# A change to a kernel

A Trainium2 kernel in raw Bass. Each change is traced through the code before it is run; then its result is given, and at the end why.

## The inputs

From the reference program:

~~~python
D_MODEL = 1024
BATCH = 1
SEQ = 256
DEPTH = 1
HEAD_DIM = 64
D_MIX = D_MODEL
MOBA_HEADS = (D_MIX // 2) // HEAD_DIM
NSA_HEADS = (D_MIX // 2) // HEAD_DIM
NSA_KV_GROUPS = 2
MOBA_BLOCK = 256
MOBA_TOPK = 3
MOBA_QCHUNK = 32
NSA_CMP_LEN = 32
NSA_CMP_STRIDE = 16
NSA_CMP_HIDDEN = 256
NSA_SLC_BLOCK = 64
NSA_SLC_TOPN = 16
NSA_WINDOW = 512
NSA_QCHUNK = 64
NSA_N_GATES = 3
REL_BUCKETS = 32
REL_MAX_EXACT = REL_BUCKETS // 2
REL_MAX_DIST = 128
N_BIAS_HEADS = MOBA_HEADS + NSA_HEADS
D_FF = 2816
RMS_EPS = 1e-6
PROJ_SIZES = (MOBA_HEADS * HEAD_DIM,) * 3 + (NSA_HEADS * HEAD_DIM,) + (NSA_KV_GROUPS * HEAD_DIM,) * 6 + (NSA_HEADS * NSA_N_GATES,)
D_IN_PROJ = sum(PROJ_SIZES)
PROJ_SPLITS = tuple(int(s) for s in np.cumsum(PROJ_SIZES)[:-1])
MIX_WIDTH = D_MODEL
PLE_DIM = 256
DA_WIDTH = MIX_WIDTH // 2
DA_HEADS = 4
DA_V_DIM = DA_WIDTH // DA_HEADS
DA_HEAD_DIM = DA_V_DIM // 2
ROT_DIM = DA_HEAD_DIM // 4
ROPE_THETA = 500000.0
Q_BLOCK = 128
HG_HEADS = 4
CHUNK = 64
def setup_inputs(seed=0):
    out = dict(first_inputs(seed))
    for name, value in second_inputs(seed + 1).items():
        if name != "x":
            out[name + "_2"] = value
    return out
def setup_inputs(seed=0):
    import zlib
    import numpy as np
    out = dict(_drawn_inputs(seed))
    spreads = {}
    factors = {'cmp_pos_k': 3.38,
     'lam_q1_2': 6.765,
     'lam_k1_2': 5.739,
     'lam_q2_2': 174.272,
     'hg_lb_gamma_2': 3.766,
     'hg_norm_g_2': 2.847,
     'ffn_conv_b_2': 6.377,
     'norm_ple_g_2': 21.254,
     'lam_k2_2': 64.0,
     'da_subln_g_2': 3.359,
     'norm_ffn_g_2': 2.862}
    for name, (base, spread) in spreads.items():
        noise = np.random.default_rng([zlib.crc32(name.encode()), seed]).standard_normal(out[name].shape)
        drawn = base * np.exp(spread * noise) if base else spread * noise
        out[name] = jnp.asarray(drawn.astype(out[name].dtype))
    for name, factor in factors.items():
        out[name] = (out[name] * factor).astype(out[name].dtype)
    return out
~~~

## The kernel

This version passes the check below. Parts that the changes do not touch are left out, as marked.

~~~python
import math
from contextlib import ExitStack
import numpy as np
import concourse.bass as bass
from concourse import mybir
F32 = mybir.dt.float32
F32R = mybir.dt.float32r
BF16 = mybir.dt.bfloat16
I32 = mybir.dt.int32
ALU = mybir.AluOpType
ACT = mybir.ActivationFunctionType
AX = mybir.AxisListType
P = 128
S = 256
M = S // P
D = 1024
KT = D // P
DFF = 2816
HID = 256
STEPS = DFF // HID
HD = 64
UNIT = 1024
RING = 6
# ... lines 24 to 33 left out
U_KW = U_FFN1 + 6 * STEPS
U_KC = U_KW + 4
U_QB = U_KC + 4
# ... lines 37 to 40 left out
U_VA = U_KA + 4
U_OUT1 = U_VA + 4
U_FFN2 = U_OUT1 + 8
U_IN2 = U_FFN2 + 6 * STEPS
U_OUT2 = U_IN2 + 32
# ... lines 46 to 59 left out
REV = 384
# ... lines 61 to 81 left out
def program(nc, t, out):
    ctx = ExitStack()
    with ctx:
# ... lines 85 to 87 left out
        def sem(name):
            if name not in sems:
                sems[name] = ctx.enter_context(nc.semaphore(name))
            return sems[name]
# ... lines 92 to 98 left out
        hhi = sb("h_hi", 2 * S, F32R)
        hlo = sb("h_lo", 2 * S, F32R)
        sg = sb("sg", 2 * HID)
        hb = sb("hb", M * 2 * HID)
# ... lines 103 to 111 left out
        bank = [ctx.enter_context(nc.psum_tensor(f"bank{i}", [P, 512], F32)) for i in range(8)]
        def av(off, shape, p0=0, np_=P, tensor=arena, row=ARENA):
            n = 1
            for s_ in shape:
                n *= s_
            dims, step = [], n
            for s_ in shape:
                step //= s_
                dims.append([step, s_])
            return bass.AP(tensor=tensor[:].tensor, offset=p0 * row + off, ap=[[row, np_]] + dims)
# ... lines 122 to 151 left out
        VBD = a1.take(512)
        CS = a1.take(240)
        CE = a1.take(240)
        CET = a1.take(256)
# ... lines 156 to 181 left out
        SS, MS, RSTD = 0, 2, 4
        NM, DEN, RC, CF = 8, 160, 208, 256
        GATES = 32
        RST8, LB, OML, LBT, LAM, LAMT = 304, 308, 316, 324, 340, 344
        COS, SIN, TRIG = 352, 368, 384
        DNM, DDEN, DRC, CW = 0, 448, 464, 496
        QSS, QMS, QR = 80, 96, 112
        CMX, CDEN, CRC, CCF = 80, 96, 112, 128
        def sm(off, n=1, p0=0, np_=P):
            return small[p0:p0 + np_, off:off + n]
# ... lines 192 to 199 left out
        def fills_at(s_):
            return s_ < 10 and s_ % 2 == 0
# ... lines 202 to 216 left out
        BLOCK1_COLS = {U_KW: 2560, U_KC: 2048, U_QB: 1536, U_QA: 0, U_KA: 512, U_VA: 1024}
# ... lines 218 to 223 stand in the diff
        def halves_of(tensor, row, off, h):
            return raw_ap(tensor, row, off, [[2 * h, 64 // h], [1, h]])
        def grown(base, pr, h):
            return raw_ap(arena, ARENA, base + pr * 512, [[1024 + h, 2], [2 * h, 256 // h], [1, h]])
        def growth(pr, h, keys):
            tensor, row, off = T_AT[h]
            nb = 1024 // h
            if keys:
# ... lines 232 to 238 stand in the diff
        def _(sp):
# ... lines 240 to 341 left out
        def _(pe):
# ... lines 343 to 348 left out
            def k_unit(slot, j, banks, w=512):
                wh = whi[:, slot * UNIT:(slot + 1) * UNIT].rearrange("p (k n) -> p k n", k=2)
                wl = wlo[:, slot * UNIT:(slot + 1) * UNIT].rearrange("p (k n) -> p k n", k=2)
                for m in range(M):
                    for kk in range(2):
                        k = 2 * j + kk
# ... lines 355 to 361 stand in the diff
                            pe.wait_ge(sem("xlo_done"), ready + 2 * m + j // 2 + 1)
# ... lines 363 to 367 left out
                        for kk in range(2):
                            k = 2 * j + kk
                            last = three(bank[banks[m]][:, 0:w], xT(xhi, k, m), xT(xlo, k, m),
                                         wh[:, kk, 0:w], wl[:, kk, 0:w], k == 0, k == KT - 1)
                        if m == M - 1:
# ... lines 373 to 378 stand in the diff
                wh = whi[:, slot * UNIT:(slot + 1) * UNIT]
                wl = wlo[:, slot * UNIT:(slot + 1) * UNIT]
                for m in range(M):
                    for n in range(2):
                        a = slice(kt * S + m * P, kt * S + (m + 1) * P)
                        c = slice(n * 512, (n + 1) * 512)
                        mm = three(bank[2 + 2 * m + n][:, :], hhi[:, a], hlo[:, a], wh[:, c], wl[:, c],
                                   first, stop)
# ... lines 387 to 397 stand in the diff
                                   wlo[:, o:o + 512], False, b == 1)
                    if ch < 3:
                        mm.then_inc(sem("acc_full"), 1)
                    else:
# ... lines 402 to 408 stand in the diff
                        for m in range(M):
                            src = hb[:, m * 512 + g * HID + kt * P:m * 512 + g * HID + (kt + 1) * P]
                            mm = pe.transpose(bank[6 + g][:, kt * S + m * P:kt * S + (m + 1) * P], src, ident)
                mm.then_inc(sem("t_full"), 1)
            def ffn(f, base, conv=False):
                n0 = STEPS * f
                def gate_up(i):
                    for j in range(4):
                        pe.wait_ge(sem("lo_done"), i * 6 + (base + 4 + j - 6 + 1))
                        if j == 0:
                            pe.wait_ge(sem("h_done"), i * 2 + 2 * n0)
                        k_unit((base + 4 + j) % RING, j, (0, 1))
                        if j == 0:
# ... lines 422 to 446 stand in the diff
                    ready(c)
# ... lines 448 to 454 left out
            def norm_chunk(n, c):
# ... lines 456 to 466 left out
            def kblock(u, banks, w=512, between=None):
                for j in range(4):
                    pe.wait_ge(sem("lo_done"), u + j + 1)
                    k_unit((u + j) % RING, j, banks, w)
                    if between:
                        between(j)
            def tgroup(g, src):
# ... lines 474 to 479 stand in the diff
                mm.then_inc(sem("tg_full"), 1)
# ... lines 481 to 490 left out
                          start=True, stop=True).then_inc(sem("rev_full"), 1)
# ... lines 492 to 511 stand in the diff
                if not fill:
# ... lines 513 to 516 left out
                if j == 0:
                    free01(3 + b)
# ... lines 519 to 523 left out
            for s_, base in ((0, U_CK), (1, U_CV)):
                pe.wait_ge(sem("z_done"), s_ + 1)
                for j in range(4):
                    u = base + j
                    pe.wait_ge(sem("lo_done"), u + 1)
                    for kk in range(4):
# ... lines 530 to 532 left out
                        last = three(bank[4 + s_][0:30, 0:256], hhi[:, zs], hlo[:, zs],
                                     whi[:, c:c + 256], wlo[:, c:c + 256], k == 0, k == 15)
                    last.then_inc(sem("w_used"), 1)
# ... lines 536 to 560 left out
            pe.wait_ge(sem("tg_done"), 6)
# ... lines 562 to 569 left out
            filler()
            filler()
            pe.wait_ge(sem("ce_done"), 1)
            for m in range(M):
                mm = pe.transpose(bank[6][0:120, m * P:(m + 1) * P], av(CE + m * 120, [120]), ident)
# ... lines 575 to 587 stand in the diff
                    pe.wait_ge(sem("tg_done"), 10)
# ... lines 589 to 627 left out
            def out_proj(base, nxt):
                kblock(base, (2, 4))
                def between(m, j):
# ... lines 631 to 637 stand in the diff
                pe.wait_ge(sem("rot_done") if p >= 4 else sem("pk_done"), 6 * (p - 3) if p >= 4 else 2 * (p + 1))
                if g >= 2:
                    pe.wait_ge(sem(f"t2_done{g % 2}"), g // 2)
                for q in range(2):
                    for m in range(M):
                        src = av(STG2 + STG2_AT[p] * 1024 + m * 512 + (2 * (g % 2) + q) * P, [P])
                        mm = pe.transpose(bank[2 + g % 2][:, q * S + m * P:q * S + (m + 1) * P], src, ident)
                mm.then_inc(sem("t2_full"), 1)
            def level(n):
# ... lines 647 to 652 stand in the diff
                elif L == 1:
                    pe.wait_ge(sem("hq_init"), 1)
                else:
                    pe.wait_ge(sem("grown_dve"), 2 * (L - 2) + pr + 1)
                    if pr == 1:
                        pe.wait_ge(sem("grown_pool"), L - 1)
                if L >= 2:
                    pe.wait_ge(sem("at_done"), 2 * (L - 2) + pr + 1)
# ... lines 661 to 678 left out
                        mm = pe.matmul(b[:, c:c + P], k, q, start=True, stop=True)
# ... lines 680 to 694 stand in the diff
            level(17)
# ... lines 696 to 710 left out
            def da_out(h):
                pe.wait_ge(sem("dw_done"), 2 * h + 2)
                if h == 0:
                    pe.wait_ge(sem("pk_done"), 16)
# ... lines 715 to 742 left out
            norm_turn(0, xg, o_ready2, sem("ot_full"), sem("olo_done"), 4)
# ... lines 744 to 749 stand in the diff
                    mm = pe.transpose(bank[0][:, k * S + m * P:k * S + (m + 1) * P],
# ... lines 751 to 761 left out
        def _(act):
            def split(v):
                if v >= UNITS:
                    return
                slot = v % RING
                act.wait_ge(sem(f"landed{slot}"), 32 * (v // RING + 1))
                if v >= RING:
                    act.wait_ge(sem("w_used"), v - RING + 1)
                act.activation(whi[:, slot * UNIT:(slot + 1) * UNIT], raw[:, slot * UNIT:(slot + 1) * UNIT],
                               ACT.Copy).then_inc(sem("hi_done"), 1)
            def split_step(base, i, j):
# ... lines 773 to 775 left out
                act.wait_ge(sem("w_used"), i * 6 + (v0 - RING + 1))
                act.activation(whi[:, slot * UNIT:(slot + 1) * UNIT], raw[:, slot * UNIT:(slot + 1) * UNIT],
                               ACT.Copy).then_inc(sem("hi_done"), 1)
            def norm_hi(n, chunks=range(4)):
                for c in chunks:
                    act.wait_ge(sem("xg_done"), 4 * n + c + 1)
                    act.activation(chunk_T(xhi, c), chunk_T(xg, c), ACT.Copy).then_inc(sem("xhi_done"), 1)
            def stats(n, src):
                for m in range(M):
                    if 2 * n + m:
                        act.wait_ge(sem("ss_done"), 2 * n + m)
                    act.activation(junk[:, :], src[:, m * D:(m + 1) * D], ACT.Square,
                                   accum_out=sm(SS + m)).then_inc(sem("ss_done"), 1)
                act.wait_ge(sem("ms_done"), 2 * n + 2)
                act.activation(sm(RSTD, 2), sm(MS, 2), ACT.Sqrt).then_inc(sem("rstd_done"), 1)
                act.wait_ge(sem("rstd_done"), n + 1)
# ... lines 792 to 798 stand in the diff
                    for m in range(M):
                        act.activation(sg[:, m * HID:(m + 1) * HID], bank[m][:, 0:HID], ACT.Silu,
                                       scale=sm(RSTD + m)).then_inc(sem("silu_done"), 1)
                def h_hi(i):
                    act.wait_ge(sem("t_full"), i + n0)
                    act.activation(hhi[:, :], bank[6][:, :], ACT.Copy).then_inc(sem("hhi_done"), 1)
                def conv_mid(i):
                    act.wait_ge(sem("t_full"), i + n0)
                    act.wait_ge(sem("cw_done"), i + 0)
                    for b in range(2):
                        act.activation(cv[:, b * S:(b + 1) * S], bank[6][:, b * S:(b + 1) * S], ACT.Identity,
                                       scale=sm(CW + 2 + b), bias=sm(CW + 6 + b)).then_inc(sem("mid_done"), 1)
                def conv_gelu(i):
                    act.wait_ge(sem("taps_done"), i * 4)
                    act.activation(sg[:, :], cv[:, :], ACT.Gelu).then_inc(sem("gelu_done"), 1)
                def conv_hi(i):
                    act.wait_ge(sem("hm_done"), i + 0)
                    act.activation(hhi[:, :], cv[:, :], ACT.Copy).then_inc(sem("hhi_done"), 1)
                def step(i):
# ... lines 818 to 824 left out
                    else:
                        h_hi(i)
                        split_step(base, i, 1)
                        split_step(base, i, 2)
# ... lines 829 to 846 stand in the diff
            for m in range(M):
                act.wait_ge(sem(f"x_in{m}"), 16)
# ... lines 849 to 857 stand in the diff
# ... lines 858 to 862 left out
            def staged(p, u_end, cols=None):
# ... lines 864 to 875 stand in the diff
                    act.activation(av(STG, [6, 2, HD]), dup(b, 0, 6), ACT.Copy, scale=r).then_inc(sem("pj_done"), 1)
                elif p == 7:
                    act.activation(av(VA, [512]), b[:, :], ACT.Copy, scale=r).then_inc(sem("pj_done"), 1)
                else:
                    act.activation(av(STG, [512]), b[:, :], ACT.Copy, scale=r).then_inc(sem("pj_done"), 1)
# ... lines 881 to 887 stand in the diff
                split(u + 3 + RING)
            for s_, u in ((0, U_CK), (1, U_CV)):
                for j in range(4):
                    split(u + j + RING)
                if s_ == 0:
# ... lines 893 to 898 stand in the diff
            def exp(a):
                for m, (lo_, n) in enumerate(((0, P), (P, S))):
# ... lines 901 to 904 left out
                    act.activation(av(EX + o, [n]), av(SC + o, [n]), ACT.Exp, scale=-1.0,
                                   bias=sm(NM + 2 * (a % 2) + m),
                                   accum_out=sm(DEN + 2 * a + m)).then_inc(sem("exp_done"), 1)
            def pt_copy(a):
                act.wait_ge(sem("pt_full"), a + 1)
                if a >= 2:
                    act.wait_ge(sem("pv_full"), a - 1)
                act.activation(av(PT + (a % 2) * REV, [REV]), bank[6 + a % 2][:, 0:REV], ACT.Copy
                               ).then_inc(sem("pt_done"), 1)
            fill = [(b, u + j, j) for b, u in ((5, U_QA), (6, U_KA), (7, U_VA)) for j in range(4)]
            def filler():
                p, u, j = fill.pop(0)
                if j == 3:
                    staged(p, u + 1)
                split(u + RING)
# ... lines 920 to 922 left out
            for ht in range(2):
                act.activation(av(HIDV + 120 * ht, [2, 4, N_CMP]),
                               raw_ap(bank[7], 512, 30 * ht, [[N_CMP, 2], [0, 4], [1, N_CMP]]),
                               ACT.Copy).then_inc(sem("hidv_done"), 1)
            filler()
            filler()
            filler()
# ... lines 930 to 945 stand in the diff
                act.wait_ge(sem("ot_full"), c + 1)
                act.activation(chunk_T(xhi, c), bank4(6 + c % 2), ACT.Copy).then_inc(sem("ohi_done"), 1)
            def out_proj(base, nrm, st):
# ... lines 949 to 958 stand in the diff
            norm_hi(3)
            for b in range(2):
                split(U_FFN2 + 6 * STEPS - 2 + b + RING)
            stats(3, x)
            act.wait_ge(sem("nx_ready"), 16)
            stats(4, x)
            def staged2(p):
                u_end = U_IN2 + 4 * p + 4
                act.wait_ge(sem("w_used"), u_end)
                if STG2_FREE.get(p, 0):
                    act.wait_ge(sem("t2_full"), STG2_FREE[p])
                if p == 7:
                    for m in range(M):
                        act.activation(av(HGS + 512 * m, [512]), bank[m][:, :], ACT.Silu, scale=sm(RSTD + m)
                                       ).then_inc(sem("pk_done"), 1)
                    return
# ... lines 975 to 981 stand in the diff
                act.wait_ge(sem("t2_full"), g + 1)
                act.activation(av(TA + (1024 if fwd else 0) + (g % 2) * 512, [512]), bank[2 + g % 2][:, :],
                               ACT.Sigmoid).then_inc(sem("sig_done"), 1)
                act.activation(av(HK + (0 if fwd else 1024) + (g % 2) * 512, [512]), bank[2 + g % 2][:, :],
                               ACT.Sigmoid, scale=-1.0).then_inc(sem(f"t2_done{g % 2}"), 1)
            for p in range(8):
                for j in range(4):
# ... lines 989 to 996 stand in the diff
# ... lines 997 to 1002 left out
            for h in range(4):
# ... lines 1004 to 1007 left out
                act.activation(av(DWT, [512]), bank[h % 2][:, :], ACT.Copy).then_inc(sem("dwt_done"), 1)
# ... lines 1009 to 1015 left out
            for c in range(4):
                act.wait_ge(sem("ot_full"), 4 + c + 1)
                act.activation(chunk_T(xhi, c), bank4(6 + c % 2), ACT.Copy).then_inc(sem("ohi_done"), 1)
# ... lines 1019 to 1028 left out
            for n in range(2):
                if n == 0:
                    act.wait_ge(sem("w_used"), U_GATE + 4)
                for m in range(M):
                    if n == 1:
                        act.wait_ge(sem("tile0_full") if m == 0 else sem("w_used"), TILE0_ALL if m == 0 else UNITS)
                    act.activation(av(STG2 + 512 * (2 * n + m), [512]), bank[(0, 6)[n] + m][:, :], ACT.Sigmoid,
                                   scale=sm(RSTD + m)).then_inc(sem("gate_done"), 1)
# ... lines 1037 to 1044 left out
        def _(dve):
            def split(v):
                if v >= UNITS:
                    return
                s_ = slice((v % RING) * UNIT, (v % RING + 1) * UNIT)
                dve.wait_ge(sem("hi_done"), v + 1)
                dve.tensor_tensor(wlo[:, s_], raw[:, s_], whi[:, s_].bitcast(F32), ALU.subtract
                                  ).then_inc(sem("lo_done"), 1)
# ... lines 1053 to 1058 left out
            def scaled(n, gain, c):
                dve.wait_ge(sem("nt_full"), 4 * n + c + 1)
                g = cols_a[:, gain + 4 * (c % 2):gain + 4 * (c % 2) + 4].unsqueeze(2).to_broadcast([P, 4, P])
                dve.tensor_tensor(chunk_T(xg, c), bank4(6 + c % 2), g, ALU.mult).then_inc(sem("xg_done"), 1)
            def norm_x(n, gain, update):
# ... lines 1064 to 1067 left out
                scaled(n, gain, 3)
            def out_proj(base, n, gain):
                update = add_proj(base)
                for j in range(4):
                    split(base + j + RING)
                update(0)
                update(1)
# ... lines 1075 to 1086 stand in the diff
                dve.wait_ge(sem("ms_done"), 2 * n + 1)
                dve.reciprocal(sm(MS, 2), sm(MS, 2)).then_inc(sem("ms_done"), 1)
# ... lines 1089 to 1102 stand in the diff
                                                 ALU.mult, ALU.mult).then_inc(sem("h_done"), 1)
                def h_lo(i):
                    dve.wait_ge(sem("hhi_done"), i + n0)
                    dve.tensor_tensor(hlo[:, :], bank[6][:, :], hhi[:, :].bitcast(F32), ALU.subtract
                                      ).then_inc(sem("hlo_done"), 1)
                def conv_weights(i):
                    dve.wait_ge(sem("hlo_done"), i + (n0 - 1))
# ... lines 1110 to 1123 left out
                def conv_mul(i):
                    dve.wait_ge(sem("gelu_done"), i + 0)
                    dve.tensor_tensor(cv[:, :], sg[:, :], bank[7][:, :], ALU.mult).then_inc(sem("hm_done"), 1)
                def conv_lo(i):
                    dve.wait_ge(sem("hhi_done"), i + n0)
                    dve.tensor_tensor(hlo[:, :], cv[:, :], hhi[:, :].bitcast(F32), ALU.subtract
                                      ).then_inc(sem("hlo_done"), 1)
                def step(i):
# ... lines 1132 to 1139 left out
                    else:
                        split_step(base, i, 0)
                        h_lo(i)
                        split_step(base, i, 1)
                        split_step(base, i, 2)
# ... lines 1145 to 1153 stand in the diff
                with dve.Fori(1, STEPS) as i:
                    step(i)
                if conv:
                    conv_weights(STEPS)
# ... lines 1158 to 1165 stand in the diff
                        dve.wait_ge(sem("acc_full"), 3 * f + c + 1)
                    else:
                        dve.wait_ge(sem("w_used"), base + 6 * STEPS)
                    dve.scalar_tensor_tensor(x_chunk(c), bank[2 + c][:, :], half, x_chunk(c), ALU.mult, ALU.add
                                             ).then_inc(sem("nx_ready"), 1)
                return update
            def add_proj(base):
                def update(c):
                    if c == 1:
                        dve.wait_ge(sem("tile0_full"), TILE0_OUT[base])
                    else:
                        dve.wait_ge(sem("w_used"), base + 4 * (c % 2) + 4)
                    dve.tensor_tensor(x_chunk(c), bank[2 + c][:, :], x_chunk(c), ALU.add
                                      ).then_inc(sem("nx_ready"), 1)
# ... lines 1180 to 1238 left out
            def small_values_end():
# ... lines 1240 to 1250 left out
                dve.tensor_tensor(sm(LAM), sm(LAMT + 1), sm(LAMT), ALU.subtract).then_inc(sem("lamt"), 1)
                chain("lamt", 3)
# ... lines 1253 to 1268 stand in the diff
                elif p == 1:
# ... lines 1270 to 1275 left out
            def tg(g):
                dve.wait_ge(sem("tg_full"), g + 1)
                dve.tensor_copy(av(T_DEST[g], [512]), bank[2 + g % 2][:, :]).then_inc(sem("tg_done"), 1)
            def z(s_):
                dve.wait_ge(sem("tg_done"), 2 + s_)
# ... lines 1281 to 1291 left out
            def filler():
                p, u, j = fill.pop(0)
                if j == 3:
                    staged(p, u + 1)
                split(u + RING)
                if p > 5 and j < 2:
                    tg(6 + 2 * (p - 6) + j)
            for j in range(3):
# ... lines 1300 to 1318 stand in the diff
            split(U_QB + 3 + RING)
# ... lines 1320 to 1374 left out
            def o_out(a):
                dve.wait_ge(sem("pv_full"), a + 1)
                b = bank[6 + a % 2]
                if a < 16:
# ... lines 1379 to 1382 left out
                    for m in range(M):
                        o = xg[:, m * D + 512 + h * HD:m * D + 512 + (h + 1) * HD]
                        last = dve.scalar_tensor_tensor(o, b[:, REV + m * HD:REV + (m + 1) * HD],
                                                        sm(CF + 2 * a + m), o, ALU.mult, ALU.add)
                    last.then_inc(sem("o_done"), 1)
# ... lines 1388 to 1394 left out
            filler()
            filler()
# ... lines 1397 to 1399 left out
            dve.tensor_scalar(sm(CDEN, 16), sm(CDEN, 16), 0.5, None, ALU.max).then_inc(sem("cd"), 1)
# ... lines 1401 to 1427 stand in the diff
                    small_values_end()
            for c in range(4):
                dve.wait_ge(sem("ohi_done"), c + 1)
                dve.tensor_tensor(chunk_T(xlo, c), bank4(6 + c % 2), chunk_T(xhi, c).bitcast(F32), ALU.subtract
                                  ).then_inc(sem("olo_done"), 1)
            out_proj(U_OUT1, 2, R_GAIN + 16)
# ... lines 1434 to 1444 left out
            dve.tensor_copy(sm(RST8, 2), sm(RSTD, 2)).then_inc(sem("rst8_done"), 1)
            rstd(4)
            dve.wait_ge(sem("rst8_done"), 1)
            dve.tensor_tensor(sm(RSTD, 2), sm(RSTD, 2), sm(RST8, 2), ALU.mult).then_inc(sem("rst8_done"), 1)
            dve.wait_ge(sem("rst8_done"), 2)
            dve.tensor_scalar(sm(RST8, 2), sm(RSTD, 2), HD ** -0.5, None, ALU.mult).then_inc(sem("rst8_done"), 1)
            def staged2(p):
                if p == 7:
                    return
                dve.wait_ge(sem("w_used"), U_IN2 + 4 * p + 4)
                if STG2_FREE.get(p, 0):
                    dve.wait_ge(sem("t2_full"), STG2_FREE[p])
# ... lines 1457 to 1463 stand in the diff
                o = {0: QT0, 1: QT0 + 512, 6: DQT, 7: DQT + 512, 8: DKT, 9: DKT + 512}[g]
                dve.tensor_copy(av(o, [512]), bank[2 + g % 2][:, :]).then_inc(sem(f"t2_done{g % 2}"), 1)
            def forget(g):
                z = 0 if g < 4 else 1
                dve.wait_ge(sem("sig_done"), g - 1)
                for q in range(2):
                    hd = 2 * (g % 2) + q
                    o = av(TA + (1024 if z == 0 else 0) + hd * S, [S])
                    dve.tensor_scalar(o, o, sm(OML + 4 * z + hd), sm(LB + 4 * z + hd), ALU.mult, ALU.add
                                      ).then_inc(sem("f_done"), 1)
# ... lines 1474 to 1490 left out
            def level(n):
                L, pr = divmod(n, 2)
# ... lines 1493 to 1495 left out
                if 1 <= L <= 7:
# ... lines 1497 to 1500 left out
                    if L >= 2:
                        dve.wait_ge(sem("grown_dve"), 2 * (L - 2) + pr + 1)
# ... lines 1503 to 1518 left out
                else:
                    dve.tensor_copy(raw_ap(arena, ARENA, AT + pr * 1024 + P, [[512, 2], [P, 2], [1, P]]), data
                                    ).then_inc(sem("at_done"), 1)
            for p in range(8):
                for j in range(4):
# ... lines 1524 to 1534 stand in the diff
            level(16)
# ... lines 1536 to 1677 left out
                pool.wait_ge(sem("pk_done"), 2 * (p + 1))
# ... lines 1679 to 1705 left out
                pool.wait_ge(sem("pk_done"), 15 + m)
# ... lines 1707 to 1738 left out
~~~

## The check

Each version is built for the chip and then run in the instruction-level simulator with its race detector on. The run must end, and the outputs must be finite and agree with the reference within bounds. A version can fail by a data race, a semaphore race, a deadlock, NaN or inf, wrong values, a read of memory that it has not written, or a refusal by the build. The simulator fills memory that was never written with NaN and refuses most reads of bytes that still belong to an earlier tile.

## Change 1, to the kernel above

~~~diff
--- before.py
+++ after.py
@@ -218,6 +218,7 @@
         def x_chunk(c):
             m, n = divmod(c, 2)
             return x[:, m * D + n * 512:m * D + n * 512 + 512]
+        BANKS2 = [(4, 5) if p_ in (1, 3) else (0, 1) for p_ in range(8)]
         T2_FIRST = {0: 0, 1: 2, 2: 4, 4: 6, 5: 8}
         STG2_AT = {0: 0, 1: 1, 2: 0, 4: 1, 5: 0}
         STG2_FREE = {0: 0, 1: 0, 2: 2, 4: 4, 5: 6}
@@ -232,7 +233,7 @@
                 return raw_ap(tensor, row, off + nb + pr * 512 // h + 1, [[-(nb + 1), 2], [2, 256 // h], [0, h]])
             return raw_ap(tensor, row, off + pr * 512 // h + 1, [[nb - 1, 2], [2, 256 // h], [0, h]])
         ROW_LOADS = 11
-        TILE0_OUT, TILE0_ALL = {U_OUT1: 3, U_OUT2: 6}, 8
+        TILE0_FFN, TILE0_OUT, TILE0_ALL = (1, 4, 7), {U_OUT1: 3, U_OUT2: 6}, 8
         NX_BASE = {1: 0, 2: 4, 3: 8, 4: 16, 5: 20}
         block = ctx.enter_context(nc.Block())
         @block.sync
@@ -355,7 +356,7 @@
                         last = three(bank[banks[m]][:, 0:w], xT(xhi, k, m), xT(xlo, k, m),
                                      wh[:, kk, 0:w], wl[:, kk, 0:w], k == 0, k == KT - 1)
                 last.then_inc(sem("w_used"), 1)
-            def tile_passes(u, banks, w=512, ready=None, slots=None, between=None):
+            def tile_passes(u, banks, w=512, ready=None, nrm=None, between=None):
                 for m in range(M):
                     for j in range(4):
                         if ready is not None and j % 2 == 0:
@@ -373,6 +374,8 @@
                             last.then_inc(sem("w_used"), 1)
                         elif j == 3:
                             last.then_inc(sem("tile0_full"), 1)
+                        if nrm is not None and (m, j) == (0, 0):
+                            norm_chunk(nrm, 3)
                         if between:
                             between(m, j)
             def down_unit(slot, kt, first, stop=False):
@@ -387,11 +390,16 @@
                 mm.then_inc(sem("w_used"), 1)
             def down_last(f, base, nxt):
                 u = base + 6 * STEPS - 2
-                pe.wait_ge(sem("hlo_done"), STEPS * (f + 1))
                 pe.wait_ge(sem("lo_done"), u + 2)
+                if f < 2:
+                    pe.wait_ge(sem("hlo_half"), f + 1)
+                else:
+                    pe.wait_ge(sem("hlo_done"), STEPS * (f + 1))
                 for ch in range(4):
                     m, n = divmod(ch, 2)
                     for b in range(2):
+                        if f < 2 and (ch, b) == (0, 1):
+                            pe.wait_ge(sem("hlo_done"), STEPS * (f + 1))
                         o = ((u + b) % RING) * UNIT + n * 512
                         a = slice(b * S + m * P, b * S + (m + 1) * P)
                         mm = three(bank[2 + ch][:, :], hhi[:, a], hlo[:, a], whi[:, o:o + 512],
@@ -402,7 +410,6 @@
                         mm.then_inc(sem("w_used"), 2)
                     if ch >= 1:
                         norm_chunk(nxt, ch - 1)
-                norm_chunk(nxt, 3)
             def turn(f, conv):
                 for g in range(2 if conv else 1):
                     for kt in range(2):
@@ -422,25 +429,27 @@
                             if not (isinstance(i, int) and i == 1 and f == 0):
                                 pe.wait_ge(sem("hlo_done"), i + (n0 - 1))
                             turn(f, conv)
-                def down(i, first=False):
+                def down(i, first=False, last=False):
                     for b in range(2):
                         if b == 0:
                             pe.wait_ge(sem("hlo_done"), i + n0)
                         pe.wait_ge(sem("lo_done"), i * 6 + (base + 4 + 4 + b - 6 + 1))
                         down_unit((base + 8 + b) % RING, b, first and b == 0)
+                        if last and b == 0:
+                            pe.wait_ge(sem("h_done"), 2 * n0 + 2 * STEPS)
+                            turn(f, conv)
                 if f > 0:
                     pe.wait_ge(sem("h_done"), 2 * n0)
-                tile_passes(base, (0, 1), ready=4 * {0: 0, 1: 2, 2: 4}[f])
+                tile_passes(base, (0, 1), ready=(0, 8, 16)[f], nrm=(0, 2, 4)[f])
                 if f == 0:
                     columns()
                 gate_up(1)
                 down(1, first=True)
-                with pe.Fori(2, STEPS) as i:
+                with pe.Fori(2, STEPS - 1) as i:
                     gate_up(i)
                     down(i)
-                pe.wait_ge(sem("h_done"), 2 * n0 + 2 * STEPS)
-                pe.wait_ge(sem("hlo_done"), n0 + STEPS - 1)
-                turn(f, conv)
+                gate_up(STEPS - 1)
+                down(STEPS - 1, last=True)
                 down_last(f, base, (1, 3, 5)[f])
             def norm_turn(nrm, src, ready, full, free, count):
                 for c in range(4):
@@ -474,6 +483,8 @@
                 pe.wait_ge(sem("pj_done"), STG_AFTER[g])
                 if g >= 2:
                     pe.wait_ge(sem("tg_done"), g - 1)
+                if g == 8:
+                    pe.wait_ge(sem("ocmp_done"), 2)
                 for q in range(2):
                     for m in range(M):
                         mm = pe.transpose(bank[2 + g % 2][:, q * S + m * P:q * S + (m + 1) * P], src(m, q), ident)
@@ -492,20 +503,19 @@
             pe.wait_ge(sem("con_in"), 16)
             pe.wait_ge(sem("gain0_in"), 16)
             pe.transpose(bank[4][:, 0:8], rows_a[0:8, :], ident[0:8, 0:8]).then_inc(sem("gain0_full"), 1)
-            for c in range(4):
+            for c in range(3):
                 norm_chunk(0, c)
             ffn(0, U_FFN1)
-            tile_passes(U_KW, (0, 1), 280, ready=4)
+            tile_passes(U_KW, (0, 1), 280, ready=4, nrm=1)
             def stg_tile(m, q):
                 return av(STG + m * 768 + q * P, [P])
             def free01(n):
                 pe.wait_ge(sem("pj_done"), 2 * n)
+            kblock(U_KC, (4, 5), between=lambda j: tgroup(0, stg_tile) if j == 2 else None)
             free01(1)
-            kblock(U_KC, (0, 1), between=lambda j: tgroup(0, stg_tile) if j == 0 else None)
-            free01(2)
             def after_kc(j):
-                if j < 3:
-                    tgroup(1 + j, lambda m, q: stg_tile(m, 2 * j + q))
+                if j >= 1:
+                    tgroup(j, lambda m, q: stg_tile(m, 2 * j - 2 + q))
             kblock(U_QB, (0, 1), between=after_kc)
             fill = list(range(12))
             def filler():
@@ -575,13 +585,12 @@
             mm.then_inc(sem("cmp_full"), 1)
             filler()
             pe.wait_ge(sem("cet_done"), 1)
+            pe.wait_ge(sem("tg_done"), 8)
             for m in range(M):
-                mm = pe.matmul(bank[5 + 2 * m][:, :], av(CET + m * P, [P], 0, 120), av(VBD, [512], 0, 120),
+                mm = pe.matmul(bank[2 + m][:, :], av(CET + m * P, [P], 0, 120), av(VBD, [512], 0, 120),
                                start=True, stop=True)
             mm.then_inc(sem("cmp_full"), 1)
             def scores(a):
-                if a == 0:
-                    pe.wait_ge(sem("ocmp_done"), 2)
                 if a >= 2:
                     pe.wait_ge(sem("ttr_done"), 2 * (a - 1))
                 if a == 16:
@@ -631,7 +640,6 @@
                     if (m, j) in ((0, 2), (1, 0), (1, 1)):
                         norm_chunk(nxt, {(0, 2): 0, (1, 0): 1, (1, 1): 2}[m, j])
                 tile_passes(base + 4, (3, 5), between=between)
-                norm_chunk(nxt, 3)
             out_proj(U_OUT1, 2)
             ffn(1, U_FFN2)
             def tgroup2(g, p):
@@ -647,6 +655,8 @@
                 L, pr = divmod(n, 2)
                 b = bank[4 + 2 * (L % 2) + pr]
                 if L == 0:
+                    if pr == 0:
+                        pe.wait_ge(sem("pk_done"), 8)
                     pe.wait_ge(sem("ksum_done"), 1)
                     pe.wait_ge(sem("t2_done0"), 1)
                     pe.wait_ge(sem("t2_done1"), 1)
@@ -680,15 +690,16 @@
                 mm.then_inc(sem("lv_full"), 1)
             for p in range(8):
                 if p == 0:
-                    tile_passes(U_IN2, (0, 1), ready=12)
+                    tile_passes(U_IN2, (0, 1), ready=12, nrm=3)
                     continue
-                pe.wait_ge(sem("pk_done"), 2 * p)
+                if p >= 2:
+                    pe.wait_ge(sem("pk_done"), 2 * (p if p >= 5 else p - 1))
                 for j in range(4):
                     u = U_IN2 + 4 * p + j
                     pe.wait_ge(sem("lo_done"), u + 1)
-                    k_unit(u % RING, j, (0, 1))
-                    if j < 2 and p - 1 in T2_FIRST:
-                        tgroup2(T2_FIRST[p - 1] + j, p - 1)
+                    k_unit(u % RING, j, BANKS2[p])
+                    if j >= 2 and p - 1 in T2_FIRST:
+                        tgroup2(T2_FIRST[p - 1] + j - 2, p - 1)
                     if p >= 4:
                         level(4 * (p - 4) + j)
             level(16)
@@ -744,6 +755,7 @@
             pe.wait_ge(sem("olo_done"), 8)
             out_proj(U_OUT2, 4)
             ffn(2, U_FFN3, conv=True)
+            norm_chunk(5, 3)
             pe.wait_ge(sem("p_in"), 16 * M)
             for k in range(2):
                 for m in range(M):
@@ -792,7 +804,7 @@
             def ffn(f, base, nrm, conv=False):
                 n0 = STEPS * f
                 def halves(i):
-                    act.wait_ge(sem("w_used"), i * 6 + (base + 2) if not isinstance(i, int) else 6 * i + base + (4 if i == 0 else 2))
+                    act.wait_ge(sem("w_used"), i * 6 + (base + 2))
                     if conv:
                         act.activation(hb[:, 0:512], bank[0][:, :], ACT.Copy, scale=sm(RSTD)).then_inc(sem("h_done"), 1)
                         return
@@ -829,18 +841,32 @@
                     halves(i)
                     for j in range(3, 6):
                         split_step(base, i, j)
+                act.wait_ge(sem("tile0_full"), TILE0_FFN[f])
+                if conv:
+                    act.activation(hb[:, 0:512], bank[0][:, :], ACT.Copy, scale=sm(RSTD)).then_inc(sem("h_done"), 1)
+                else:
+                    act.activation(sg[:, 0:HID], bank[0][:, 0:HID], ACT.Silu, scale=sm(RSTD)).then_inc(sem("silu_done"), 1)
                 for j in range(3):
                     split(base + j + RING)
-                halves(0)
+                if not conv:
+                    act.wait_ge(sem("w_used"), base + 4)
+                    act.activation(sg[:, HID:2 * HID], bank[1][:, 0:HID], ACT.Silu,
+                                   scale=sm(RSTD + 1)).then_inc(sem("silu_done"), 1)
                 split(base + 3 + RING)
                 with act.Fori(1, STEPS) as i:
                     step(i)
                 if conv:
                     conv_mid(STEPS)
                     conv_gelu(STEPS)
+                    act.wait_ge(sem("w_used"), base + 6 * STEPS - 2)
                     conv_hi(STEPS)
-                else:
-                    h_hi(STEPS)
+                    return
+                act.wait_ge(sem("t_full"), n0 + STEPS)
+                for kt in range(2):
+                    if kt:
+                        act.wait_ge(sem("w_used"), base + 6 * STEPS - 2)
+                    act.activation(hhi[:, kt * S:(kt + 1) * S], bank[6][:, kt * S:(kt + 1) * S], ACT.Copy
+                                   ).then_inc(sem("hhi_done" if kt else "hhi_half"), 1)
             norm_hi(0)
             for v in range(RING):
                 split(v)
@@ -849,9 +875,9 @@
             stats(0, x)
             ffn(0, U_FFN1, 0)
             norm_hi(1)
+            stats(1, x)
             for b in range(2):
                 split(U_FFN1 + 6 * STEPS - 2 + b + RING)
-            stats(1, x)
             def small_functions():
                 act.wait_ge(sem("pre_exp"), 1)
                 act.activation(sm(LBT, 16), sm(LBT, 16), ACT.Exp).then_inc(sem("exp_pre"), 1)
@@ -864,12 +890,10 @@
                 if STG_FREE.get(p, 0):
                     act.wait_ge(sem("tg_full"), STG_FREE[p])
                 act.wait_ge(sem("w_used"), u_end)
-                r, b = sm(RSTD), bank[0]
+                r, b = sm(RSTD), bank[4 if p == 1 else 0]
                 if p == 0:
                     act.activation(av(VW, [P]), b[:, 128:256], ACT.Copy, scale=r)
-                    for m in range(M):
-                        act.activation(sm(GATES + 24 * m, 24), bank[m][:, 256:280], ACT.Sigmoid,
-                                       scale=sm(RSTD + m)).then_inc(sem("gates_done"), 1)
+                    act.activation(sm(GATES, 24), b[:, 256:280], ACT.Copy, scale=r).then_inc(sem("gates_raw"), 1)
                     act.activation(av(STG, [2, 2, HD]), dup(b, 0, 2), ACT.Copy, scale=r).then_inc(sem("pj_done"), 1)
                 elif p == 1:
                     act.activation(av(VS, [P]), b[:, 384:512], ACT.Copy, scale=r)
@@ -881,7 +905,7 @@
             for p, u in ((0, U_KW), (1, U_KC), (2, U_QB)):
                 for j in range(3):
                     split(u + j + RING)
-                    if p == 2 and j == 1:
+                    if p == 2 and j == 2:
                         act.wait_ge(sem("zf_done"), 2)
                         act.activation(hhi[:, 0:480], av(Z, [480]), ACT.Copy).then_inc(sem("zhi_done"), 1)
                 staged(p, u + 4)
@@ -893,6 +917,8 @@
                     act.wait_ge(sem("zf_done"), 4)
                     act.wait_ge(sem("w_used"), U_CV)
                     act.activation(hhi[:, 0:480], av(Z + 480, [480]), ACT.Copy).then_inc(sem("zhi_done"), 1)
+                    act.wait_ge(sem("gates_raw"), 2)
+                    act.activation(sm(GATES, 48), sm(GATES, 48), ACT.Sigmoid).then_inc(sem("gates_done"), 1)
                 act.wait_ge(sem("w_used"), u + 4)
                 act.activation(av(EX + 256 * s_, [256], 0, 30), bank[4 + s_][0:30, 0:256], ACT.Silu
                                ).then_inc(sem("hid_done"), 1)
@@ -930,16 +956,16 @@
             act.wait_ge(sem("cs_done"), 1)
             act.activation(av(CE, [240]), av(CS, [240]), ACT.Exp, scale=HD ** -0.5).then_inc(sem("ce_done"), 1)
             filler()
-            filler()
             act.wait_ge(sem("cmp_full"), 4)
             act.activation(av(CET, [S], 0, 120), bank[6][0:120, 0:S], ACT.Copy).then_inc(sem("cet_done"), 1)
+            filler()
             for s_ in range(24 + 1):
                 if s_ < 24:
                     exp(s_)
+                if 1 <= s_:
+                    pt_copy(s_ - 1)
                 if fills_at(s_):
                     filler()
-                if 1 <= s_:
-                    pt_copy(s_ - 1)
                 if s_ == 17:
                     small_functions()
             for c in range(4):
@@ -949,10 +975,12 @@
                 for j in range(4):
                     split(base + j + RING)
                 norm_hi(nrm, (0, 1))
-                for j in range(4, 7):
+                split(base + 4 + RING)
+                norm_hi(nrm, (2,))
+                split(base + 5 + RING)
+                norm_hi(nrm, (3,))
+                for j in (6, 7):
                     split(base + j + RING)
-                norm_hi(nrm, (2, 3))
-                split(base + 7 + RING)
                 stats(st, x)
             out_proj(U_OUT1, 2, 2)
             ffn(1, U_FFN2, 2)
@@ -975,7 +1003,7 @@
                 o = {3: HV, 6: DV}[p] if p in (3, 6) else STG2 + 1024 * STG2_AT[p]
                 if p in (0, 4):
                     act.wait_ge(sem("rst8_done"), 2 if p == 0 else 3)
-                act.activation(av(o, [512]), bank[0][:, :], ACT.Copy, scale=sm(RST8 if p == 4 else RSTD)
+                act.activation(av(o, [512]), bank[BANKS2[p][0]][:, :], ACT.Copy, scale=sm(RST8 if p == 4 else RSTD)
                                ).then_inc(sem("pk_done"), 1)
             def sigmoids(g):
                 fwd = g < 4
@@ -989,8 +1017,8 @@
                     if j == 3:
                         staged2(p)
                     split(U_IN2 + 4 * p + j + RING)
-                    if j < 2 and p in (2, 3):
-                        sigmoids(2 * (p - 1) + j)
+                    if j >= 2 and p in (2, 3):
+                        sigmoids(2 * (p - 1) + j - 2)
             def da_exp(h):
                 for i in range(2):
                     act.wait_ge(sem("dnm_done"), 2 * h + i + 1)
@@ -1075,12 +1103,13 @@
                 scaled(n, gain, 0)
                 update(2)
                 scaled(n, gain, 1)
-                for j in range(4, 7):
+                split(base + 4 + RING)
+                scaled(n, gain, 2)
+                split(base + 5 + RING)
+                update(3)
+                scaled(n, gain, 3)
+                for j in (6, 7):
                     split(base + j + RING)
-                update(3)
-                scaled(n, gain, 2)
-                scaled(n, gain, 3)
-                split(base + 7 + RING)
             def rstd(n):
                 dve.wait_ge(sem("ss_done"), 2 * n + 2)
                 dve.tensor_scalar(sm(MS, 2), sm(SS, 2), 1.0 / D, EPS, ALU.mult, ALU.add).then_inc(sem("ms_done"), 1)
@@ -1089,14 +1118,13 @@
                 dve.wait_ge(sem("rstd_done"), n + 1)
             def ffn(f, base, nrm, conv=False):
                 n0 = STEPS * f
-                def halves(i):
+                def halves(i, tiles=range(M)):
                     if conv:
-                        dve.wait_ge(sem("w_used"), i * 6 + (base + 2) if not isinstance(i, int)
-                                    else 6 * i + base + (4 if i == 0 else 2))
+                        dve.wait_ge(sem("w_used"), base + 4 if isinstance(i, int) else i * 6 + (base + 2))
                         dve.tensor_scalar(hb[:, 512:1024], bank[1][:, :], sm(RSTD + 1), None, ALU.mult
                                           ).then_inc(sem("h_done"), 1)
                         return
-                    for m in range(M):
+                    for m in tiles:
                         dve.wait_ge(sem("silu_done"), i * 2 + (2 * n0 + m + 1))
                         dve.scalar_tensor_tensor(hb[:, m * 512:m * 512 + HID], bank[m][:, HID:2 * HID],
                                                  sm(RSTD + m), sg[:, m * HID:(m + 1) * HID],
@@ -1145,9 +1173,11 @@
                     halves(i)
                     for j in range(3, 6):
                         split_step(base, i, j)
+                if not conv:
+                    halves(0, (0,))
                 for j in range(3):
                     split(base + j + RING)
-                halves(0)
+                halves(0, (1,))
                 split(base + 3 + RING)
                 if f == 0:
                     columns()
@@ -1158,8 +1188,12 @@
                     conv_taps(STEPS)
                     conv_mul(STEPS)
                     conv_lo(STEPS)
-                else:
-                    h_lo(STEPS)
+                    return
+                for kt in range(2):
+                    dve.wait_ge(sem("hhi_done" if kt else "hhi_half"), n0 + STEPS if kt else f + 1)
+                    dve.tensor_tensor(hlo[:, kt * S:(kt + 1) * S], bank[6][:, kt * S:(kt + 1) * S],
+                                      hhi[:, kt * S:(kt + 1) * S].bitcast(F32), ALU.subtract
+                                      ).then_inc(sem("hlo_done" if kt else "hlo_half"), 1)
             def add_ffn(f, base, half=0.5):
                 def update(c):
                     if c < 3:
@@ -1253,16 +1287,16 @@
                 dve.tensor_scalar(sm(LAM), sm(LAM), LAMBDA_INIT, None, ALU.subtract).then_inc(sem("lam_done"), 1)
             ffn(0, U_FFN1, 0)
             norm_x(1, R_GAIN + 8, add_ffn(0, U_FFN1))
+            rstd(1)
             for b in range(2):
                 split(U_FFN1 + 6 * STEPS - 2 + b + RING)
-            rstd(1)
             def staged(p, u_end):
                 if STG_FREE.get(p, 0):
                     dve.wait_ge(sem("tg_full"), STG_FREE[p])
                 dve.wait_ge(sem("w_used"), u_end)
-                r, b = sm(RSTD + 1), bank[1]
+                r, b = sm(RSTD + 1), bank[5 if p == 1 else 1]
                 if p == 0:
-                    dve.wait_ge(sem("gates_done"), 2)
+                    dve.tensor_scalar(sm(GATES + 24, 24), b[:, 256:280], r, None, ALU.mult).then_inc(sem("gates_raw"), 1)
                     dve.tensor_scalar(av(VW + P, [P]), b[:, 128:256], r, None, ALU.mult)
                     dve.tensor_scalar(av(STG + 768, [2, 2, HD]), dup(b, 0, 2), r, None, ALU.mult
                                       ).then_inc(sem("pj_done"), 1)
@@ -1300,19 +1334,18 @@
                 split(U_KW + j + RING)
             staged(0, U_KW + 4)
             split(U_KW + 3 + RING)
-            split(U_KC + RING)
+            for j in range(3):
+                split(U_KC + j + RING)
             tg(0)
-            split(U_KC + 1 + RING)
-            split(U_KC + 2 + RING)
             staged(1, U_KC + 4)
             split(U_KC + 3 + RING)
             split(U_QB + RING)
+            split(U_QB + 1 + RING)
             tg(1)
             z(0)
-            split(U_QB + 1 + RING)
+            split(U_QB + 2 + RING)
             tg(2)
             z_lo(0)
-            split(U_QB + 2 + RING)
             tg(3)
             z(1)
             staged(2, U_QB + 4)
@@ -1401,27 +1434,27 @@
             dve.wait_ge(sem("cd"), 2)
             dve.reciprocal(sm(CRC, 16), sm(CDEN, 16)).then_inc(sem("cd"), 1)
             dve.wait_ge(sem("cd"), 3)
-            dve.wait_ge(sem("gates_done"), 2)
+            dve.wait_ge(sem("gates_done"), 1)
             dve.tensor_tensor(sm(CCF, 16), sm(CRC, 16), raw_ap(small, 512, GATES, [[3, 16]]), ALU.mult
                               ).then_inc(sem("cd"), 1)
             dve.wait_ge(sem("cd"), 4)
-            filler()
             dve.wait_ge(sem("cmp_full"), 5)
             for m in range(M):
                 dve.tensor_tensor(raw_ap(xg, 2 * D, m * D + 512, [[HD, 8], [1, HD]]),
-                                  bank[5 + 2 * m][:, :].rearrange("p (h d) -> p h d", h=8),
+                                  bank[2 + m][:, :].rearrange("p (h d) -> p h d", h=8),
                                   raw_ap(small, 512, CCF + 8 * m, [[1, 8], [0, HD]]), ALU.mult
                                   ).then_inc(sem("ocmp_done"), 1)
+            filler()
             dve.wait_ge(sem("ocmp_done"), 2)
             for s_ in range(24 + 2):
                 if s_ < 24:
                     ttr(s_)
-                if fills_at(s_):
-                    filler()
                 if 1 <= s_ <= 24:
                     coef(s_ - 1)
                 if s_ >= 2:
                     o_out(s_ - 2)
+                if fills_at(s_):
+                    filler()
                 if s_ == 16:
                     small_values()
                 if s_ == 18:
@@ -1457,7 +1490,7 @@
                 o = {3: HV, 6: DV}[p] + 512 if p in (3, 6) else STG2 + 1024 * STG2_AT[p] + 512
                 if p == 4:
                     dve.wait_ge(sem("rst8_done"), 3)
-                dve.tensor_scalar(av(o, [512]), bank[1][:, :], sm(RST8 + 1 if p == 4 else RSTD + 1), None, ALU.mult
+                dve.tensor_scalar(av(o, [512]), bank[BANKS2[p][1]][:, :], sm(RST8 + 1 if p == 4 else RSTD + 1), None, ALU.mult
                                   ).then_inc(sem("pk_done"), 1)
             def turned2(g):
                 dve.wait_ge(sem("t2_full"), g + 1)
@@ -1524,11 +1557,11 @@
                     if j == 3:
                         staged2(p)
                     split(U_IN2 + 4 * p + j + RING)
-                    if j < 2 and p in (1, 5, 6):
-                        turned2(T2_FIRST[p - 1] + j)
-                    if j < 2 and p in (2, 3):
-                        forget(2 * (p - 1) + j)
-                    if (p, j) == (3, 2):
+                    if j >= 2 and p in (1, 5, 6):
+                        turned2(T2_FIRST[p - 1] + j - 2)
+                    if j >= 2 and p in (2, 3):
+                        forget(2 * (p - 1) + j - 2)
+                    if (p, j) == (3, 3):
                         hg_prepare()
                     if p >= 4:
                         level(4 * (p - 4) + j)
~~~

### Trace

1. Inventory, in diff order.
- `BANKS2`: IN2 groups p=1 and p=3 use banks 4/5. `TILE0_FFN=(1,4,7)`: values for `tile0_full`.
- `tile_passes`: new `nrm`; `norm_chunk(nrm, 3)` follows pass (m,j)=(0,0) on PE. `down_last` uses `hlo_half` and loses its trailing `norm_chunk(nxt, 3)`.
- `ffn` on PE: the last `turn` moves between the two units of `down(STEPS-1)`; the loop is shortened.
- PE: `tgroup` 8 waits `ocmp_done`; the startup norm loop is `range(3)`; U_KC goes to banks 4/5; compressed output goes to banks 2/3; `out_proj` loses `norm_chunk(nxt, 3)`; the IN2 waits and `tgroup2` positions change; `norm_chunk(5, 3)` follows the last ffn.
- ACT: tile-0 silu on `tile0_full`, split final `h_hi`, gates through `gates_raw`, reordered splits and fillers.
- DVE: the matching changes to `halves`, final `h_lo`, `staged`, `tg`, `out_proj`, `ocmp` and `forget`.

2. Values of `tile0_full`. PE increments once per `tile_passes`: ffn 0 gives 1, U_KW 2, OUT1 3, ffn 1 4, IN2 5, OUT2 6, ffn 2 7, the gate 8. `TILE0_FFN` and the existing `TILE0_OUT` agree with this. ACT reads bank 0 while PE fills bank 1, which are different banks.

3. Last step of an ffn, with base b and 6·STEPS = 66. `down(10, last=True)` uses units b+62 and b+63; `down_last` uses b+64 and b+65. After unit b+62 PE waits for `h_done` at 2·n0+22. ACT's `halves(10)` waits `w_used` 60+b+2 = b+62, met by `gate_up(10)`, and it precedes `split_step` 3 to 5. The wait is met. The removed `hlo_done` wait n0+10 is the one made at b==0 of this `down`, so bank 6 is free. ACT overwrites the kt=1 half of `hhi` only after `w_used` b+64, when unit b+63 has been consumed. The kt=0 half was consumed before `turn`, since matmuls complete in program order. These orders hold.

4. Could ACT and DVE meet in bank 6 in the split final copy? ACT's kt=0 copy increments `hhi_half`; DVE's kt=0 subtract then reads `bank[6]`, while ACT's kt=1 copy waits only `w_used`. No printed line orders those two reads. The Trainium skill's page on PSUM says ScalarE and VectorE reads of one bank and quadrant at once collide, even in disjoint columns. So a possible bank conflict stands here. It depends on timing: ACT's last split and DVE's last split both precede these copies.

5. The moved norm chunk at a steady boundary, OUT1 to ffn 1. Pass (0,0) of U_FFN2 needs unit OUT1+8, which is split index 2+RING and is queued before `norm_hi(2, (0, 1))` on ACT. Then `norm_chunk(2,3)` runs and DVE's `scaled(…, 3)` can proceed. Units OUT1+10 and OUT1+11 are split after `scaled` 1 and 2, which need PE's chunks 1 and 2, both already issued. This boundary closes.

6. The boundaries ffn 0 to U_KW and ffn 1 to IN2. Step 10 of the loop splits b+64 through b+69, so the first four units of the next projection are split before ACT reaches `norm_hi(1)` or `norm_hi(3)`. PE's (0,0) pass can run and then issue chunk 3. This also closes.

7. The same question at startup: does anything split unit 0 before ACT needs chunk 3? PE now runs `for c in range(3): norm_chunk(0, c)` and then `ffn(0, U_FFN1)`, whose `tile_passes(base, (0, 1), ready=(0, 8, 16)[f], nrm=(0, 2, 4)[f])` runs pass (0,0) before `norm_chunk(0, 3)`. Pass (0,0) multiplies by `wh` and `wl` of the first ring slot. Those bytes come from ACT's `split(0)` (`whi`, `hi_done`) and DVE's `split(0)` (`wlo`, `lo_done`), which waits `hi_done` 1. The exact wait line in `tile_passes` is among lines left out, but the operands must be ordered behind `lo_done` 1, as the printed users of weights are.

8. ACT's queue at that time. The printed order is `norm_hi(0)`, then `for v in range(RING):` with `split(v)`. `norm_hi` defaults to `chunks=range(4)` and waits `xg_done` at 1, 2, 3 and 4 before the first split. The only printed increment of `xg_done` is in DVE's `scaled`, which first waits `nt_full` at 4n+c+1; for n=0, c=3 that is 4. Chunk 3 of the first norm is transposed by `norm_chunk(0, 3)` alone.

9. By hand: PE issues chunks 0, 1 and 2, so `nt_full` reaches 3. DVE scales three chunks and `xg_done` reaches 3. ACT copies chunks 0 to 2 to `xhi` and waits for `xg_done` 4. PE enters pass (0,0); chunk 0's `xlo_done` can arrive, but `lo_done` is 0. `lo_done` 1 needs `hi_done` 1, which needs ACT past `norm_hi(0)`; that needs `xg_done` 4, then `nt_full` 4, then PE past pass (0,0). The cycle closes over PE, ACT and DVE.

10. Is there an escape? ScalarE's queue is strict FIFO by the Trainium skill's page on TensorE, so `split(0)` cannot pass the blocked wait. A DVE order that splits early does not help, because its split waits `hi_done`. In the version before, `range(4)` put chunk 3 ahead of any weighted pass, so ACT's order was satisfiable. The counts `v + 1` and `4 * n + c + 1` leave no room for an extra `hi_done` or `xg_done` increment in unseen lines.

11. Remaining places. `gates_raw` gets 1 from ACT and 1 from DVE before the wait for 2; `gates_done` 1 follows. U_KC in banks 4/5 is read through `bank[4 if p == 1 else 0]` and `bank[5 if p == 1 else 1]`, matching PE. The compressed result in banks 2/3 waits `tg_done` 8, and `tgroup` 8 waits `ocmp_done` 2, so it is read before those banks are rewritten. `BANKS2` is applied on PE, ACT and DVE alike, and level 0 waits `pk_done` 8, after p=3 leaves banks 4/5.

12. Weighing: the bank 6 overlap is possible, late and dependent on timing. The startup cycle is met first, on every schedule, before any weight matmul. The forecast is that PE, ACT and DVE stop at the first pass of the first ffn, a deadlock.

Verdict before the run: it deadlocks (chance of passing: 4 in 100).

### Result

The version deadlocked.

~~~text
DeadlockException: Deadlock detected!
simulate(): machine quiescent with 34 timeline(s) still parked — deadlock:
  core 0 I-3870: parked on SemWait { wait: SyncWait { sync_type: semaphore, id: 116, ant_name: Some("xg_done"), wait_mode: sem_ge_imm, wait_value: Some(4), wait_reg: None }, receive_overhead_ns: 8 }
  core 0 I-4830: parked on SemWait { wait: SyncWait { sync_type: semaphore, id: 115, ant_name: Some("nt_full"), wait_mode: sem_ge_imm, wait_value: Some(4), wait_reg: None }, receive_overhead_ns: 7 }
[cut]
~~~

## Trying a fix

Steps 7 to 9 found this cycle. ACT's `norm_hi(0)` is likely I-3870, parked on `xg_done` 4; I-4830 on `nt_full` 4 matches DVE's `scaled` for chunk 3. Both need PE's chunk 3. Reordering ACT alone leaves DVE blocked, so PE must issue chunk 3 first; the message is cut.

~~~diff
--- before.py
+++ after.py
@@ -441,5 +441,5 @@
                 if f > 0:
                     pe.wait_ge(sem("h_done"), 2 * n0)
-                tile_passes(base, (0, 1), ready=(0, 8, 16)[f], nrm=(0, 2, 4)[f])
+                tile_passes(base, (0, 1), ready=(0, 8, 16)[f], nrm=(None, 2, 4)[f])
                 if f == 0:
                     columns()
@@ -504,5 +504,5 @@
             pe.wait_ge(sem("gain0_in"), 16)
             pe.transpose(bank[4][:, 0:8], rows_a[0:8, :], ident[0:8, 0:8]).then_inc(sem("gain0_full"), 1)
-            for c in range(3):
+            for c in range(4):
                 norm_chunk(0, c)
             ffn(0, U_FFN1)
~~~

PE again transposes four startup chunks before any weighted pass, so `nt_full` and `xg_done` reach 4 and both split queues can start. `None` prevents a fifth transpose; every later norm keeps its moved chunk and its count of four. The risk is a fault the early stop hid: the bank 6 reads of the split final copy, the changed bank use, or a wait in left-out lines. The printed counts agree, so a pass is likely. Chance of passing: 85 in 100.

The patched version failed with a data race.

~~~text
PsumBankConflict: PSUM bank conflict (core 0): DVE READ(bank6) and the earlier Activation READ(bank6) both use PSUM bank 6, partitions 0-31, and nothing orders them: the earlier instruction is Activation instruction #111 and engine DVE is only synchronized with Activation instructions through #110. Two engines may not access one 2048-byte PSUM bank within the same 32-partition quadrant at the same time, reads included and whether or not their bytes overlap (here partitions 0-127 on Activation and 0-127 on DVE): the bank is one single-ported RAM per partition and the hardware does not arbitrate. On trn2 the NEFF runs to completion and NRT reports TRAINIUM_NC_ERROR_TYPE_PSUM_COLLISION (NRT_EXEC_COMPLETED_WITH_ERR, code 1004), a colliding read can return corrupted data and a colliding Activation or DVE write is mostly dropped; measured for every pairing of a PE write, an Activation read or write and a DVE read or write in one block, clean across quadrants and across banks. Order the two with a semaphore wait, or put them on different banks. (neuron-cc's scheduler fences such pairs, in a
~~~

### A second try, on top of the first

The run shows the startup deadlock gone and a fault it hid now showing. The message, cut at its end, names DVE's read of bank 6 and the earlier Activation instruction #111; DVE is synchronized with Activation only through #110. These are likely DVE's kt=0 subtract, which waits `hhi_half`, and ACT's kt=1 copy, which waits only `w_used` at `base + 6 * STEPS - 2`. The change's split of `h_hi(STEPS)` set this off: `hhi_half` counts the kt=0 copy alone, so both engines may read `bank[6]` at once. The kt=1 pair is ordered by `hhi_done`. The repair must order the kt=0 subtract before the kt=1 copy. A wait of ACT on `hlo_half` at `f + 1` does so and keeps the halves; making DVE wait for both copies would lose the early half.

~~~diff
--- before.py
+++ after.py
@@ -866,4 +866,5 @@
                     if kt:
                         act.wait_ge(sem("w_used"), base + 6 * STEPS - 2)
+                        act.wait_ge(sem("hlo_half"), f + 1)
                     act.activation(hhi[:, kt * S:(kt + 1) * S], bank[6][:, kt * S:(kt + 1) * S], ACT.Copy
                                    ).then_inc(sem("hhi_done" if kt else "hhi_half"), 1)
~~~

Bank 6 is now read in one chain: ACT kt=0, DVE kt=0, ACT kt=1, DVE kt=1. DVE's first subtract needs only `hhi_half`, which ACT has already raised, so the new wait cannot close a cycle, and `hlo_half` rises once per ffn for f 0 and 1. What remains is a later fault still hidden, in the moved banks of the compressed output or in fillers whose lines are left out. Chance of passing: 84 in 100.

The patched version passed the check.

The run confirms that both faults are gone for the simulator; the patched version was not run on a chip. The patch cures the bank 6 conflict by ordering the reads. It gives up any overlap of DVE's kt=0 subtract with ACT's kt=1 copy, and the first try gave up the moved chunk 3 at startup. No run tested the `hlo_half` wait without the startup lines. The first try said that PE must issue chunk 3 first, which is too strict. Putting `split(0)` ahead of the chunk 3 step on both ACT and DVE would also break the cycle, since pass (0,0) needs only unit 0. That was not run, and DVE's startup lines are left out. The second try's "must" is too strict as well: making DVE's kt=0 subtract wait for both copies would also order the two reads, as the try itself notes.

## Why change 1 failed

The first deciding rule is that each engine meets its waits in its own program order; the Trainium skill's page on TensorE gives ScalarE and VectorE strict FIFO queues. Before the change, `range(4)` put chunk 3 ahead of any weighted pass. A chip would hang as well (not run). Later boundaries can move chunk 3 because their first units are split before the `norm_hi` that needs it.

The second rule is the one that step 4 takes from the Trainium skill's page on PSUM: two engines may not read one bank in the same quadrant at once, disjoint columns included. Before the change a single copy of all of bank 6, `h_hi(STEPS)`, was followed by DVE's `h_lo(STEPS)`, which waits `hhi_done`, so no ACT read of that turn was left to meet it. Splitting the copy left its second half with no order against DVE's first subtract.

The trace in hindsight. The forecast was right about the first failure, and steps 7 to 9 decided it. Step 6 leans on left-out lines for `v0` in `split_step`, step 7 for the weight wait inside `tile_passes`, and step 9 for `xlo_done` arriving while DVE still has chunk 3 ahead. PE's own wait stays unprinted, so which one parks is not settled.

Step 4 had found the second fault, which the deadlock hid until the first patch removed it. Step 12 called it dependent on timing; the checker refused it because nothing orders the two reads. In the patched version ACT's kt=1 copy waits `act.wait_ge(sem("hlo_half"), f + 1)`.

To carry over. When a producer step is moved behind a consumer pass on one engine, follow that pass's other operands through every engine's queue, and check the startup case separately, where no earlier loop has already prepared them. A second suspicion found on the way should be mended in the same patch, even where the first fault is met earlier.
